# A change to a kernel

A Trainium2 kernel in raw Bass. Each change is traced through the code before it is run; then its result is given, and at the end why.

## The inputs

From the reference program:

~~~python
D_MODEL = 2048
BATCH = 1
SEQ = 512
DEPTH = 1
SB_HEADS = 8
SB_HEAD_DIM = 128
SB_WIDTH = SB_HEADS * SB_HEAD_DIM
SB_BLOCK = 128
HG_HEADS = 8
HG_KEY_DIM = 128
HG_VAL_DIM = 128
HG_K_WIDTH = HG_HEADS * HG_KEY_DIM
HG_V_WIDTH = HG_HEADS * HG_VAL_DIM
HG_CHUNK = 64
IN_COLS = 3 * SB_WIDTH + 2 * HG_K_WIDTH + 2 * HG_V_WIDTH + 2 * D_MODEL
D_FF = 5632
CONV_WIDTH = 3
EPS = 1e-6
kernel_name = "hybrid_stickbreaking_hgrn2_convffn"
_drawn_inputs = setup_inputs
def setup_inputs(seed: int = 0) -> dict:
    key = jax.random.key(seed)
    ks = jax.random.split(key, 16)
    f32 = jnp.float32
    nrm = lambda k, shape, s: jax.random.normal(k, shape, f32) * s
    return {
        "x": nrm(ks[0], (BATCH, SEQ, D_MODEL), 1.0),
        "g_mix": 1.0 + nrm(ks[1], (DEPTH, D_MODEL), 0.02),
        "w_in": nrm(ks[2], (DEPTH, D_MODEL, IN_COLS), D_MODEL ** -0.5),
        "g_q": 1.0 + nrm(ks[3], (DEPTH, SB_HEAD_DIM), 0.02),
        "g_k": 1.0 + nrm(ks[4], (DEPTH, SB_HEAD_DIM), 0.02),
        "lb_logits": nrm(ks[5], (DEPTH + 1, HG_K_WIDTH), 0.5),
        "g_hg_out": 1.0 + nrm(ks[6], (DEPTH, HG_VAL_DIM), 0.02),
        "p_a": nrm(ks[7], (DEPTH, SB_WIDTH, D_MODEL), SB_WIDTH ** -0.5),
        "p_b": nrm(ks[8], (DEPTH, HG_V_WIDTH, D_MODEL), HG_V_WIDTH ** -0.5),
        "w_o": nrm(ks[9], (DEPTH, D_MODEL, D_MODEL), D_MODEL ** -0.5),
        "g_ffn": 1.0 + nrm(ks[10], (DEPTH, D_MODEL), 0.02),
        "w_up": nrm(ks[11], (DEPTH, D_MODEL, 2 * D_FF), D_MODEL ** -0.5),
        "conv_w": nrm(ks[12], (DEPTH, CONV_WIDTH, 2 * D_FF), CONV_WIDTH ** -0.5),
        "conv_b": nrm(ks[13], (DEPTH, 2 * D_FF), 0.02),
        "w_down": nrm(ks[14], (DEPTH, D_FF, D_MODEL), D_FF ** -0.5),
    }
def setup_inputs(seed=0):
    import zlib
    import numpy as np
    out = dict(_drawn_inputs(seed))
    spreads = {}
    factors = {'g_mix': 4.102,
     'g_q': 28.393,
     'g_k': 26.674,
     'lb_logits': 2.908,
     'g_hg_out': 8.0,
     'g_ffn': 13.263,
     'conv_b': 13.085}
    for name, (base, spread) in spreads.items():
        noise = np.random.default_rng([zlib.crc32(name.encode()), seed]).standard_normal(out[name].shape)
        drawn = base * np.exp(spread * noise) if base else spread * noise
        out[name] = __import__('jax').numpy.asarray(drawn.astype(out[name].dtype))
    for name, factor in factors.items():
        out[name] = (out[name] * factor).astype(out[name].dtype)
    return out
~~~

## The kernel

This version passes the check below. Parts that the changes do not touch are left out, as marked.

~~~python
import numpy as np
import concourse.bass as bass
from concourse import mybir
F32 = mybir.dt.float32
F32R = mybir.dt.float32r
I32 = mybir.dt.int32
ALU = mybir.AluOpType
ACT = mybir.ActivationFunctionType
P = 128
SEQ = 512
DM = 2048
KT = DM // P
HEADS = 8
FF = 5632
FT = FF // P
# ... lines 16 to 23 left out
LEVELS = 7
HEAD_UNITS = 22
HEAD_TILES = 11
HEADS_PER_BODY = 2
BODY1 = HEADS_PER_BODY * HEAD_UNITS
UNITS1 = HEADS * HEAD_UNITS
# ... lines 30 to 50 stand in the diff
            (A22, T4, 2, 0), (S1, T1, 2, 1), (S3, T3, 3, 0)]
DVE_STEPS4 = 7
TILES2 = HEADS * HEAD_TILES
TILES3 = TILES2 + 2 * KT
ROW = [0, 512, 896, 1152, 1280]
P_MIX, P_FFN, P_CONV = 0, KT, 2 * KT
# ... lines 57 to 60 left out
NPAR = P_GQ + 3
EXP_LN_SET, SIGMOID_SET = 6, 2
DVE_STEPS1, ACT_STEPS1 = 110, 18
class Steps:
    def __init__(self, eng, sem):
        self.eng, self.sem, self.base, self.n = eng, sem, 0, 0
# ... lines 67 to 69 left out
    def wait(self, back=0):
        self.eng.wait_ge(self.sem, self.base + (self.n - back))
def build_program(nc, x_t, wstream, wslots, params, out_t):
    gates_dram = nc.dram_tensor("gates_scratch", (KT, 2, P, SEQ), F32, kind="Internal").ap()
    base = (nc.sbuf_base + 63) // 64 * 64
    T = SEQ * 4
    def sb(name, cols, at, dt=F32):
        return nc.alloc_sbuf_tensor_at(name, [P, cols], dt, offset=base + at)
# ... lines 78 to 81 left out
    R2 = R1 + 2 * KT * T
# ... lines 83 to 94 left out
    NZ = ROW[4]
# ... lines 96 to 100 left out
    at = R3 + 12 * NZ
    S = sb("S", NB * SEQ, at)
# ... lines 103 to 117 left out
    c0 = R4 + 12 * T
# ... lines 119 to 125 left out
    c1 = c0 + 24 * P + 4 * LEVELS * 64
# ... lines 127 to 129 left out
    w4_lo = [sb(f"w4_lo{j}", WC, a, F32R) for j, a in enumerate(ring_at)]
    w4_hi = [sb(f"w4_hi{j}", WC, a + 4 * WC, F32R) for j, a in enumerate(ring_at)]
# ... lines 132 to 138 left out
    t_raw = sb("t_raw", 4 * HALF, c0)
    assert c0 + 2 * T <= c1
    s_at = [R1 + 28 * K, R1 + 60 * K, R4 - 4 * T, R4 - 2 * T] + [R4 + 2 * T * j for j in range(4)]
    s_hi = [sb(f"s_hi{j}", SEQ, a, F32R) for j, a in enumerate(s_at)]
    s_raw = [sb(f"s_raw{j}", SEQ, a + T) for j, a in enumerate(s_at)]
    s_lo = [sb(f"s_lo{j}", SEQ, a + T, F32R) for j, a in enumerate(s_at)]
# ... lines 145 to 152 stand in the diff
    ones = sb("ones", P, c0)
    c0 += 4 * P
    par = sb("par", NPAR, c0)
    c0 = (c0 + 4 * NPAR + 31) // 32 * 32
    lb = sb("lb", 4 * HEADS, c0)
    c0 += 16 * HEADS
    gq_s = sb("gq_s", 1, c0)
    wait_cell = sb("wait_cell", 1, c0 + 32)
# ... lines 161 to 163 left out
    bank = [nc.alloc_psum_tensor(f"bank{j}", [P, SEQ], F32) for j in range(8)]
    Z = bank[2:6]
    misc_a, misc_b = bank[6], bank[7]
    BANKS2, BANKS3 = [2, 3, 4, 5], [6, 7]
    sem = nc.alloc_semaphore
# ... lines 169 to 177 left out
    sumsq_ready, rms_sum, rms_ms, rms_rs, rms_step = (
        sem(n) for n in ("sumsq_ready", "rms_sum", "rms_ms", "rms_rs", "rms_step"))
# ... lines 180 to 189 left out
    yb_ready = sem("yb_ready")
    gate_stored = [sem(f"gate_stored{j}") for j in range(2)]
    y_hi_ready, y_ready = sem("y_hi_ready"), sem("y_ready")
    gate_in = [sem(f"gate_in{j}") for j in range(2)]
    gate_sig, m_raw_ready, m_hi_ready, m_ready = (
        sem("gate_sig"), sem("m_raw_ready"), sem("m_hi_ready"), sem("m_ready"))
    xr_in = [sem(f"xr_in{j}") for j in range(2)]
    h_stored = [sem(f"h_stored{j}") for j in range(2)]
    h_sq_ready, v_raw_ready, t_step, t_ready, v_hi_ready, v_ready = (
        sem("h_sq_ready"), sem("v_raw_ready"), sem("t_step"), sem("t_ready"), sem("v_hi_ready"), sem("v_ready"))
    w4_in = [sem(f"w4_in{j}") for j in range(RING)]
    w4_step, w4_sums, w4_hi_ready, w4_ready, slot_done = (
        sem("w4_step"), sem("w4_sums"), sem("w4_hi_ready"), sem("w4_ready"), sem("slot_done"))
    p1_ready, up_out, first_out, a_ready, dve4_step = (
        sem("p1_ready"), sem("up_out"), sem("first_out"), sem("a_ready"), sem("dve4_step"))
    pad_ready, conv_start, conv_ready, silu_ready = (
# ... lines 206 to 226 stand in the diff
            return bass.AP(tensor=a.tensor, offset=a.offset, ap=[list(a.ap[0]), [SEQ + P, NB], [1, P]])
        return bass.AP(tensor=a.tensor, offset=a.offset + m,
                       ap=[list(a.ap[0]), [SEQ + P, NB], [2 * m, 64 // m], [1, m]])
    def halves(t, m, c=SEQ):
        return t[:, 0:c].rearrange("p (g two r) -> p g two r", two=2, r=m)
    LEVEL_AT = {0: (0, 0), 1: (0, 256), 2: (1, 0), 3: (1, 256), 4: (0, 0), 5: (0, 256), 6: (1, 0)}
    ROUND = [(0, 1, 2, 3), (4, 5, 6)]
    with nc.Block() as block:
        @block.sync
        def _(sp_):
            def load_unit(n, slot):
                sp_.dma_start(w_raw[slot][:, :], wstream[n, :, :]
                              if isinstance(n, int) else wstream[bass.ds(n, 1), :, :]
                              .rearrange("o p c -> (o p) c")).then_inc(w_in_slot[slot], 16)
# ... lines 241 to 261 left out
        def _(pool):
# ... lines 263 to 294 left out
            with pool.Fori(0, HEADS) as h:
                for k in range(4):
                    j, which = k % 2, k // 2
# ... lines 298 to 316 left out
            with pool.Fori(0, KT // 2 - 1) as r:
                for j in range(2):
                    pool.wait_ge(tile_out, r * 2 + (2 + TILES3 + j + 1))
                    pool.dma_start(cols(out_t, r * 2 + j), hb[j][:, :]).then_inc(h_stored[j], 16)
                    pool.dma_start(xr[j][:, :], cols(x_t, r * 2 + (j + 2))).then_inc(xr_in[j], 16)
            for j in range(2):
                c = KT - 2 + j
                pool.wait_ge(tile_out, 2 + TILES3 + c + 1)
# ... lines 325 to 341 stand in the diff
            def split_hi(n, slot, arrived):
                act.wait_ge(w_in_slot[slot], arrived)
                act.wait_ge(unit_done, n + 1)
                act.activation(w_hi[slot][:, :], w_raw[slot][:, :], ACT.Copy).then_inc(w_hi_ready, 1)
# ... lines 346 to 473 left out
            with act.Fori(0, KT // 2) as i:
                for c in range(2):
                    for p in range(2):
# ... lines 477 to 480 left out
                        if p == 1:
                            act.wait_ge(m_raw_ready, i * 2 + (c + 1))
                            act.activation(cols(m_hi, i * 2 + c), cols(m_raw, i * 2 + c),
                                           ACT.Copy).then_inc(m_hi_ready, 1)
            def tile3(c):
                i = c // 2
                act.wait_ge(tile_out, 2 + TILES3 + c + 1)
                if c % 2 == 0 and i >= 3:
                    act.wait_ge(v_ready, i - 2)
                at_ = SEQ * (1 - c % 2)
                act.activation(v_raw[i % 3][:, at_:at_ + SEQ], hb[c % 2][:, :], ACT.Copy,
                               scale=col(par, P_FFN + c)).then_inc(v_raw_ready, 1)
                act.activation(sq[:, :], hb[c % 2][:, :], ACT.Square).then_inc(h_sq_ready, 1)
            def hi_kp(i):
# ... lines 495 to 508 stand in the diff
                    split_ahead(START3, i, 4, p)
                    if p == 0 and 0 < i < 6:
                        hi_kp(i - 1)
                    if p % 2 == 1:
                        tile3(2 * i + p // 2)
            split_ahead(START3, KP - 1, 4, 0)
# ... lines 515 to 620 stand in the diff
            def split_lo(n, slot):
                dve.wait_ge(w_hi_ready, n + 1)
                dve.tensor_tensor(w_lo[slot][:, :], w_raw[slot][:, :], w_hi[slot][:, :].bitcast(F32),
# ... lines 624 to 632 left out
            dve.sem_inc(tile_out, 2)
# ... lines 634 to 894 left out
            def tile3(c):
                j, i = c % 2, c // 2
                done = START3 + 2 * c + 2 if i < KP - 1 else START4 - 1 + j
# ... lines 898 to 907 left out
            def t_sums(i):
                v = v_raw[i % 3]
                dve.wait_ge(v_raw_ready, 2 * i + 2)
                if i > 0:
                    dve.wait_ge(v_ready, i)
# ... lines 913 to 918 left out
            def lo_kp(i):
                dve.wait_ge(v_hi_ready, i + 1)
                dve.tensor_tensor(part(v_lo[i], 0, 3), part(v_raw[i % 3], 0, 3), part(v_hi[i], 0, 3).bitcast(F32),
                                  ALU.subtract)
                dve.tensor_tensor(part(v_lo[i], 3, 4), t_raw[:, :], part(v_hi[i], 3, 4).bitcast(F32),
# ... lines 924 to 934 stand in the diff
                                  blocks(w, 0).unsqueeze(1).broadcast_to((P, 2, P)),
                                  blocks(w, A22, 2).rearrange("p (a c) -> p a c", a=2),
                                  ALU.add).then_inc(w4_step, 1)
                dve.wait_ge(w4_step, u * 2 + 1)
# ... lines 939 to 949 stand in the diff
                for p in range(4):
                    split_ahead(START3, i, 4, p)
# ... lines 952 to 954 left out
                        lo_kp(i - 1)
                    if p == 3 and i < 6:
# ... lines 957 to 1011 stand in the diff
                    ins.then_inc(dve4_step, 1)
                elif which == 0:
# ... lines 1014 to 1110 stand in the diff
            def three(out, slot, kk, hi, lo, first, last):
                wh = w_hi[slot][:, kk * P:(kk + 1) * P]
                wl = w_lo[slot][:, kk * P:(kk + 1) * P]
                nc.tensor.matmul(out, wh, hi, start=first, stop=False)
                nc.tensor.matmul(out, wh, lo, start=False, stop=False)
                return nc.tensor.matmul(out, wl, hi, start=False, stop=last)
            def unit(n, slot, b, hi, lo, k0, first, last, ready=None, step=None, halfway=None):
                pe.wait_ge(w_ready, n + 1)
                for kk in range(UK):
                    if ready is not None and kk % step == 0:
                        pe.wait_ge(ready, (k0 + kk) // step + 1)
                    ins = three(bank[b][:, :], slot, kk, cols(hi, k0 + kk), cols(lo, k0 + kk),
# ... lines 1123 to 1125 left out
                ins.then_inc(unit_done, 1)
# ... lines 1127 to 1131 left out
            def to_tokens():
                for b in range(NB):
                    ins = nc.tensor.transpose(misc_b[:, b * P:(b + 1) * P], v_in[:, b * P:(b + 1) * P], ident[:, :])
                ins.then_inc(vt_done, 1)
            def mix(out):
                for b in range(NB):
                    ins = nc.tensor.matmul(out[:, b * P:SEQ], v_tok[:, b * P:(b + 1) * P],
# ... lines 1139 to 1228 left out
            def unit3(i, p, c, half):
                if half == 0:
                    pe.wait_ge(tile_out, i * 2 + (TILES3 + c + 1))
                pe.wait_ge(m_ready, UK * (half + 1))
                unit(i * 4 + (START3 + p), p, BANKS3[c], m_hi, m_lo, UK * half, half == 0, half == 1)
            with pe.Fori(0, KP - 1) as i:
                for p in range(4):
# ... lines 1236 to 1294 stand in the diff
def weight_stream(w_in, p_a, p_b, w_o):
    s = np.empty((START4, P, UC), np.float32)
# ... lines 1297 to 1299 left out
        order = [h, H + h, 2 * H + h, 4 * H + h, 3 * H + h, 5 * H + h, 6 * H + h,
                 7 * H + 2 * h, 7 * H + 2 * h + 1, 7 * H + KT + 2 * h, 7 * H + KT + 2 * h + 1]
# ... lines 1302 to 1305 left out
    s[START3:START4] = column_tiles(w_o).reshape(UNITS3, P, UC)
    s[START4 - 3], s[START4 - 2] = s[START4 - 2].copy(), s[START4 - 3].copy()
    return s
def slot_stream(w_up, w_down):
    s = np.empty((SLOTS, P, SC), np.float32)
# ... lines 1311 to 1323 stand in the diff
def kernel(x, g_mix, w_in, g_q, g_k, lb_logits, g_hg_out, p_a, p_b, w_o, g_ffn, w_up, conv_w, conv_b, w_down):
    import concourse.bacc as bacc
    from concourse.bass_utils import run_bass_kernel_spmd
    f = lambda a: np.asarray(a)
    x, g_mix, w_in, g_q, g_k, lb_logits, g_hg_out, p_a, p_b, w_o, g_ffn, w_up, conv_w, conv_b, w_down = map(
# ... lines 1329 to 1341 left out
    out = nc.dram_tensor("out_t", (P, KT * SEQ), F32, kind="ExternalOutput").ap()
# ... lines 1343 to 1345 left out
~~~

## The check

Each version is built for the chip and then run in the instruction-level simulator with its race detector on. The run must end, and the outputs must be finite and agree with the reference within bounds. A version can fail by a data race, a semaphore race, a deadlock, NaN or inf, wrong values, a read of memory that it has not written, or a refusal by the build. The simulator fills memory that was never written with NaN and refuses most reads of bytes that still belong to an earlier tile.

## Change 1, to the kernel above

~~~diff
--- before.py
+++ after.py
@@ -30,21 +30,42 @@
 UNITS2 = 2 * KT
 UNITS3 = 2 * KT
 GROUP = 4
-GROUPS = FT // GROUP
 START2 = UNITS1
 START3 = START2 + UNITS2
 START4 = START3 + UNITS3
 HALF = SEQ // 2
 KP = KT // 2
+CYCLE = KP + GROUP
 RING = 6
 SC = 4 * P
 WC = 7 * P
-CYCLE = KP + GROUP
-FIRST = GROUP * KP
-BODY = 2 * GROUP * CYCLE
-BODIES = (GROUPS - 1) // 2
-TAIL = FIRST + BODIES * BODY
-SLOTS = TAIL + KT
+GROUPS_F = [[0, 1]] + [list(range(4 * g + 2, 4 * g + 6)) for g in range(10)] + [[FT - 2, FT - 1]]
+STAGES, END_STAGES, END = 2, 8, 168
+def feed_forward_slots():
+    def down(g, cs):
+        return ("down", [(c, d0[g] + c) for c in cs], GROUPS_F[g])
+    slots, d0 = [], list(range(0, 11 * KT, KT)) + [0]
+    d0[11] = d0[10] + 12
+    for f in range(FT):
+        slots += [("up", f, kp) for kp in range(KP)]
+        if 2 <= f < 6:
+            slots += [down(0, range(4 * (f - 2) + 2 * j, 4 * (f - 2) + 2 * j + 2)) for j in range(2)]
+        elif f >= 6:
+            slots += [down((f - 2) // 4, [4 * ((f - 2) % 4) + j]) for j in range(4)]
+    slots += [down(10, [c]) for c in range(8, 12)]
+    slots += [down(11, [c, c + 1]) for c in range(0, KT, 2)]
+    d0[10] += KT
+    return slots + [down(10, [c]) for c in range(12, KT)]
+TABLE = feed_forward_slots()
+SLOTS = len(TABLE)
+LOOP0, BODY, LOOPS = 56, 96, 4
+LOOP_END = LOOP0 + LOOPS * BODY
+UPS = [sum(t[0] == "up" for t in TABLE[:n]) for n in range(SLOTS + 1)]
+START_F = [TABLE.index(("up", f, 0)) for f in range(FT)]
+assert SLOTS == 528 and TABLE[LOOP0] == ("up", 6, 0) and TABLE[LOOP_END] == ("up", 38, 0)
+DOWNS = sorted((d, c) for t in TABLE if t[0] == "down" for c, d in t[1])
+assert END == min(d for t in TABLE[START_F[-1] + CYCLE:] for c, d in t[1])
+assert [d for d, c in DOWNS] == list(range(len(GROUPS_F) * KT))
 S4, A12, A22, A11, S1, S3, S2 = range(7)
 B21, B22, B11, T1, T3, T2, T4 = range(7)
 PRODUCTS = [(A11, B11, 0, 0), (S2, T2, 0, 1), (A12, B21, 1, 0), (S4, B22, 1, 1),
@@ -145,8 +166,9 @@
     PAD = 2
     a_pad = [sb("a_gate", SEQ + PAD, tile[8]), sb("a_val", SEQ + PAD, tile[8] + T + 32)]
     y_gate, y_val = sb("y_gate", SEQ, tile[10] + 64), sb("y_val", SEQ, tile[11] + 64)
-    stage = [sb(f"stage{j}", SEQ, c0 + 64 + T * j) for j in range(2)]
-    assert c0 + 64 + 2 * T <= c1
+    stage = [sb(f"stage{j}", SEQ, c0 + 64 + T * j) for j in range(STAGES)]
+    assert c0 + 64 + STAGES * T <= c1
+    stage_end = [sb(f"stage_end{j}", SEQ, R2 + T * j) for j in range(END_STAGES)]
     u_sum, v_sum, g_sum = sb("u_sum", HALF, 28 * K), sb("v_sum", HALF, 29 * K), sb("g_sum", SEQ, 30 * K)
     r_tok4 = sb("r_tok4", SEQ, 46 * K)
     c0 = c1
@@ -206,21 +228,38 @@
         sem("pad_ready"), sem("conv_start"), sem("conv_ready"), sem("silu_ready"))
     s_raw_ready, s_hi_ready, s_ready = sem("s_raw_ready"), sem("s_hi_ready"), sem("s_ready")
     down_out = sem("down_out")
-    added = [sem(f"added{j}") for j in range(2)]
+    added = [sem(f"added{j}") for j in range(STAGES + END_STAGES)]
     stage_free = sem("stage_free")
     act_step, dve_step = sem("act_step"), sem("dve_step")
     def cols(t, j, n=SEQ):
         return t[:, bass.ds(j * n, n)] if not isinstance(j, int) else t[:, j * n:(j + 1) * n]
     def col(t, j):
         return t[:, bass.ds(j, 1)] if not isinstance(j, int) else t[:, j:j + 1]
-    def slot(i, c):
-        at_ = FIRST + c
-        up = (c < 0 or c % CYCLE < KP) and (not isinstance(i, int) or FIRST + i * BODY + c < TAIL)
-        return i * BODY + at_, at_ % RING, i * (BODY // RING) + (at_ // RING + 1), up
-    def up_before(i, c):
-        return i * (2 * GROUP * KP) + (FIRST + (c if c < 0 else c // CYCLE * KP + c % CYCLE))
-    def exists(i, c):
-        return not isinstance(i, int) or FIRST + i * BODY + c < SLOTS
+    def place(n):
+        if isinstance(n, int):
+            return n, n % RING, n // RING + 1
+        i, c = n
+        at_ = LOOP0 + c
+        return i * BODY + at_, at_ % RING, i * (BODY // RING) + (at_ // RING + 1)
+    def entry(n):
+        return TABLE[n] if isinstance(n, int) else TABLE[LOOP0 + n[1]]
+    def later(n, k):
+        return n + k if isinstance(n, int) else (n[0], n[1] + k)
+    def is_up(n):
+        return entry(n)[0] == "up"
+    def exists(n):
+        return not isinstance(n, int) or n < SLOTS
+    def ups_before(n):
+        return UPS[n] if isinstance(n, int) else n[0] * (UPS[LOOP0 + BODY] - UPS[LOOP0]) + UPS[LOOP0 + n[1]]
+    def group_of(n, f):
+        return f if isinstance(n, int) else n[0] * 8 + f
+    def stage_of(d):
+        if d < END:
+            return stage[d % STAGES], added[d % STAGES], 16 * (d // STAGES + 1)
+        j = (d - END) % END_STAGES
+        return stage_end[j], added[STAGES + j], 16 * ((d - END) // END_STAGES + 1)
+    def down_of(n, d):
+        return d if isinstance(n, int) else n[0] * 32 + d
     def diagonal(m):
         a = S[:, 0:1]
         if m == 0:
@@ -325,17 +364,20 @@
                 pool.dma_start(cols(out_t, c), hb[j][:, :]).then_inc(h_stored[j], 16)
             for j in range(2):
                 pool.wait_ge(h_stored[j], 16 * KT // 2)
-            pool.sem_inc(stage_free, 2)
-            for d in range(GROUPS * KT):
-                c = d % KT
+            pool.sem_inc(stage_free, STAGES)
+            seen = 0
+            for d, c in DOWNS:
+                buf, done, _ = stage_of(d)
                 pool.wait_ge(down_out, GROUP + d + 1)
-                pool.dma_start(out_t[:, c * SEQ:(c + 1) * SEQ], stage[d % 2][:, :],
-                               accum_op=ALU.add).then_inc(added[d % 2], 16)
-                if d > 0:
-                    pool.wait_ge(added[(d - 1) % 2], 16 * ((d - 1) // 2 + 1))
+                pool.dma_start(out_t[:, c * SEQ:(c + 1) * SEQ], buf[:, :], accum_op=ALU.add).then_inc(done, 16)
+                while seen < (d if d < END else d - END_STAGES + 2):
+                    _, done, value = stage_of(seen)
+                    pool.wait_ge(done, value)
                     pool.sem_inc(stage_free, 1)
-            for j in range(2):
-                pool.wait_ge(added[j], 16 * GROUPS * KT // 2)
+                    seen += 1
+            for d in range(seen, len(DOWNS)):
+                _, done, value = stage_of(d)
+                pool.wait_ge(done, value)
         @block.scalar
         def _(act):
             steps = Steps(act, act_step)
@@ -495,14 +537,14 @@
                 act.wait_ge(t_ready, i + 1)
                 act.activation(v_hi[i][:, 0:3 * HALF], v_raw[i % 3][:, 0:3 * HALF], ACT.Copy)
                 act.activation(v_hi[i][:, 3 * HALF:VC], t_raw[:, :], ACT.Copy).then_inc(v_hi_ready, 1)
-            def hi_slot(i, c):
-                if exists(i, c):
-                    n, ring, loads, up = slot(i, c)
-                    if up:
-                        act.wait_ge(w4_sums, up_before(i, c) + 1)
+            def hi_slot(n):
+                if exists(n):
+                    at_, ring, loads = place(n)
+                    if is_up(n):
+                        act.wait_ge(w4_sums, ups_before(n) + 1)
                     else:
                         act.wait_ge(w4_in[ring], loads * 16)
-                    width = WC if up else SC
+                    width = WC if is_up(n) else SC
                     act.activation(w4_hi[ring][:, 0:width], w4_raw[ring][:, 0:width], ACT.Copy).then_inc(w4_hi_ready, 1)
             for i in range(KP - 1):
                 for p in range(4):
@@ -515,106 +557,116 @@
             split_ahead(START3, KP - 1, 4, 1)
             act.wait_ge(unit_done, WSLOTS + START4 - 2)
             hi_kp(5)
-            hi_slot(0, -FIRST)
+            hi_slot(0)
             hi_kp(6)
-            hi_slot(0, 1 - FIRST)
+            hi_slot(1)
             tile3(KT - 2)
-            hi_slot(0, 2 - FIRST)
-            def p1_copy(i, fl):
-                act.wait_ge(slot_done, i * BODY + (FIRST + (fl * KP if fl < 0 else fl * CYCLE) + KP))
-                f = fl + GROUP
-                if fl >= 0:
-                    act.wait_ge(first_out, 2)
-                    act.wait_ge(up_out, i * (2 * GROUP) + (f - 2))
+            hi_slot(2)
+            def p1_copy(n, f):
+                act.wait_ge(slot_done, place(n)[0] - n_since(n, f))
+                if f > 1:
+                    act.wait_ge(first_out, 1)
+                    act.wait_ge(up_out, group_of(n, f - 1))
                 elif f > 0:
-                    act.wait_ge((first_out, up_out)[f % 2], (f + 1) // 2)
-                b0 = 4 * (f % 2) if fl < 0 else 0
+                    act.wait_ge(up_out, 1)
+                b0 = 4 * (f == 1)
                 act.activation(g_sum[:, 0:HALF], bank[b0][:, 0:HALF], ACT.Copy).then_inc(p1_ready, 1)
-            def conv_term(i, fl, which):
-                f = i * (2 * GROUP) + (fl + GROUP)
-                act.wait_ge(a_ready, f * 2 + (which + 1))
-                if not isinstance(f, int) or f > 0:
-                    act.wait_ge(s_raw_ready, f)
-                at_ = f * 4 + (P_CONV + 4 * FT * which)
+            def n_since(n, f):
+                return (n if isinstance(n, int) else LOOP0 + n[1]) - (START_F[f] + KP)
+            def conv_term(n, f, which):
+                fn = group_of(n, f)
+                act.wait_ge(a_ready, fn * 2 + (which + 1))
+                if f > 0:
+                    act.wait_ge(s_raw_ready, fn)
+                at_ = fn * 4 + (P_CONV + 4 * FT * which)
                 act.activation((y_gate, y_val)[which][:, :], a_pad[which][:, PAD:PAD + SEQ], ACT.Identity,
                                scale=col(par, at_ + 2), bias=col(par, at_ + 3)).then_inc(conv_start, 1)
-            def silu(i, fl):
-                act.wait_ge(conv_ready, i * (2 * GROUP) + (fl + GROUP + 1))
+            def silu(n, f):
+                act.wait_ge(conv_ready, group_of(n, f + 1))
                 act.activation(y_gate[:, :], y_gate[:, :], ACT.Silu).then_inc(silu_ready, 1)
-            def s_high(i, fl):
-                act.wait_ge(s_raw_ready, i * (2 * GROUP) + (fl + GROUP + 1))
-                k = (fl + GROUP) % 8
-                act.activation(s_hi[k][:, :], s_raw[k][:, :], ACT.Copy).then_inc(s_hi_ready, 1)
-            def take_down(i, c):
-                fl, ci = c // CYCLE, c % CYCLE - KP
-                if isinstance(i, int) and FIRST + i * BODY + c >= TAIL:
-                    d = FIRST + i * BODY + c - TAIL + (GROUPS - 1) * KT
+            def s_high(n, f):
+                act.wait_ge(s_raw_ready, group_of(n, f + 1))
+                act.activation(s_hi[f % 8][:, :], s_raw[f % 8][:, :], ACT.Copy).then_inc(s_hi_ready, 1)
+            def take_down(n):
+                act.wait_ge(slot_done, place(n)[0] + 1)
+                for c, d in entry(n)[1]:
+                    if d < END:
+                        act.wait_ge(stage_free, down_of(n, d + 1))
+                    elif d >= END + END_STAGES:
+                        act.wait_ge(stage_free, STAGES + d - END_STAGES + 1)
+                    act.activation(stage_of(d)[0][:, :], bank[GROUP + d % GROUP][:, :], ACT.Copy).then_inc(down_out, 1)
+            act.sem_inc(down_out, GROUP)
+            def position(n):
+                hi_slot(later(n, 3))
+                at_ = n if isinstance(n, int) else LOOP0 + n[1]
+                kind = TABLE[at_]
+                if kind[0] == "down":
+                    f = max(g for g in range(FT) if START_F[g] <= at_)
+                    q = at_ - START_F[f]
                 else:
-                    d = i * (8 * GROUP) + (GROUP * fl + ci)
-                j, b = (c % 2, 4 + c % 4)
-                act.wait_ge(slot_done, i * BODY + (FIRST + c + 1))
-                act.wait_ge(stage_free, d + 1)
-                act.activation(stage[j][:, :], bank[b][:, :], ACT.Copy).then_inc(down_out, 1)
-            act.sem_inc(down_out, GROUP)
-            for c in range(-FIRST, 0):
-                hi_slot(0, c + 3)
-                if c == -FIRST:
+                    f, q = kind[1], kind[2]
+                if at_ == 0:
                     tile3(KT - 1)
-                if c == 2 - FIRST:
+                if at_ == 2:
                     act.wait_ge(unit_done, WSLOTS + START4)
                     hi_kp(7)
-                if c == 6 - FIRST:
+                if at_ == 6:
                     inv_sqrt_start(rms_ms, 2, rms_rs)
-                fl, q = c // KP, c % KP
-                if fl > -GROUP:
+                if f in (1, 2) and q < KP:
                     if q == 0:
-                        p1_copy(0, fl - 1)
+                        p1_copy(n, f - 1)
                     if q == 2:
-                        if fl == 1 - GROUP:
+                        if f == 1:
                             for j in range(2):
                                 act.wait_ge(h_stored[j], 16 * KT // 2)
-                        conv_term(0, fl - 1, 0)
+                        conv_term(n, f - 1, 0)
                     if q == 3:
-                        conv_term(0, fl - 1, 1)
+                        conv_term(n, f - 1, 1)
                     if q == 4:
-                        silu(0, fl - 1)
+                        silu(n, f - 1)
                     if q == 7:
-                        s_high(0, fl - 1)
-            p1_copy(0, -1)
-            conv_term(0, -1, 0)
-            conv_term(0, -1, 1)
-            def body4(i):
+                        s_high(n, f - 1)
+                if f > 2:
+                    if q == 1:
+                        silu(n, f - 1)
+                    if q == 6:
+                        s_high(n, f - 1)
+                if 2 <= f < 6:
+                    if q == KP:
+                        p1_copy(n, f)
+                    if q == KP + 1:
+                        take_down(later(n, -1))
+                        conv_term(n, f, 0)
+                        conv_term(n, f, 1)
+                        take_down(n)
+                if 6 <= f < FT - 1:
+                    if q > KP:
+                        take_down(later(n, -1))
+                    if q == KP:
+                        p1_copy(n, f)
+                    if q == KP + 2:
+                        conv_term(n, f, 0)
+                    if q == KP + 3:
+                        conv_term(n, f, 1)
+                        take_down(n)
+                if f == FT - 1:
+                    if q == KP:
+                        p1_copy(n, f)
+                        conv_term(n, f, 0)
+                        conv_term(n, f, 1)
+                        silu(n, f)
+                    if q > KP:
+                        take_down(later(n, -1))
+                    if q == KP + 2:
+                        s_high(n, f)
+            for n in range(LOOP0):
+                position(n)
+            with act.Fori(0, LOOPS) as i:
                 for c in range(BODY):
-                    fl, q = divmod(c, CYCLE)
-                    hi_slot(i, c + 3)
-                    if q > KP:
-                        take_down(i, c - 1)
-                    if q == 1:
-                        silu(i, fl - 1)
-                    if q == 6:
-                        s_high(i, fl - 1)
-                    if q == KP:
-                        p1_copy(i, fl)
-                    if isinstance(i, int) and fl == 2 * GROUP - 1:
-                        if q == KP:
-                            conv_term(i, fl, 0)
-                            conv_term(i, fl, 1)
-                            silu(i, fl)
-                        if q == KP + 2:
-                            s_high(i, fl)
-                    else:
-                        if q == KP + 2:
-                            conv_term(i, fl, 0)
-                        if q == KP + 3:
-                            conv_term(i, fl, 1)
-                            take_down(i, c)
-            with act.Fori(0, BODIES - 1) as i:
-                body4(i)
-            body4(BODIES - 1)
-            for c in range(BODY, BODY + KT):
-                hi_slot(BODIES - 1, c + 3)
-                take_down(BODIES - 1, c - 1)
-            take_down(BODIES - 1, BODY + KT - 1)
+                    position((i, c))
+            for n in range(LOOP_END, SLOTS):
+                position(n)
+            take_down(SLOTS - 1)
         @block.vector
         def _(dve):
             steps = Steps(dve, dve_step)
@@ -924,11 +976,11 @@
                                   ALU.subtract).then_inc(v_ready, 1)
             def blocks(t, j, n=1):
                 return t[:, j * P:(j + n) * P]
-            def sums(i, c):
-                if not exists(i, c) or not slot(i, c)[3]:
+            def sums(n):
+                if not exists(n) or not is_up(n):
                     return
-                n, ring, loads, up = slot(i, c)
-                u = up_before(i, c)
+                at_, ring, loads = place(n)
+                u = ups_before(n)
                 w = w4_raw[ring]
                 dve.wait_ge(w4_in[ring], loads * 16)
                 dve.tensor_tensor(blocks(w, S1, 2).rearrange("p (a c) -> p a c", a=2),
@@ -939,11 +991,11 @@
                 dve.tensor_tensor(blocks(w, S2), blocks(w, S1), blocks(w, A11), ALU.add).then_inc(w4_step, 1)
                 dve.wait_ge(w4_step, u * 2 + 2)
                 dve.tensor_tensor(blocks(w, S4), blocks(w, A12), blocks(w, S2), ALU.add).then_inc(w4_sums, 1)
-            def lo_slot(i, c):
-                if exists(i, c):
-                    n, ring, loads, up = slot(i, c)
-                    width = WC if up else SC
-                    dve.wait_ge(w4_hi_ready, n + 1)
+            def lo_slot(n):
+                if exists(n):
+                    at_, ring, loads = place(n)
+                    width = WC if is_up(n) else SC
+                    dve.wait_ge(w4_hi_ready, at_ + 1)
                     dve.tensor_tensor(w4_lo[ring][:, 0:width], w4_raw[ring][:, 0:width],
                                       w4_hi[ring][:, 0:width].bitcast(F32), ALU.subtract).then_inc(w4_ready, 1)
             for i in range(KP - 1):
@@ -957,55 +1009,55 @@
                         t_sums(i)
             split_ahead(START3, KP - 1, 4, 0)
             split_ahead(START3, KP - 1, 4, 1)
-            sums(0, -FIRST)
+            sums(0)
             lo_kp(5)
             t_sums(6)
-            sums(0, 1 - FIRST)
-            lo_slot(0, -FIRST)
+            sums(1)
+            lo_slot(0)
             lo_kp(6)
             tile3(KT - 2)
-            sums(0, 2 - FIRST)
-            lo_slot(0, 1 - FIRST)
-            def combine(i, fl):
-                f = i * (2 * GROUP) + (fl + GROUP)
-                b0 = 4 * (fl % 2) if fl < 0 else 0
-                dve.wait_ge(p1_ready, f + 1)
+            sums(2)
+            lo_slot(1)
+            def combine(n, f):
+                fn = group_of(n, f)
+                b0 = 4 * (f == 1)
+                dve.wait_ge(p1_ready, fn + 1)
                 dve.tensor_tensor(u_sum[:, :], bank[b0][:, HALF:SEQ], g_sum[:, 0:HALF],
                                   ALU.subtract).then_inc(dve4_step, 1)
-                dve.wait_ge(dve4_step, f * DVE_STEPS4 + 1)
+                dve.wait_ge(dve4_step, fn * DVE_STEPS4 + 1)
                 dve.tensor_tensor(v_sum[:, :], u_sum[:, :], bank[b0 + 3][:, 0:HALF],
                                   ALU.subtract).then_inc(dve4_step, 1)
                 dve.scalar_tensor_tensor(out=g_sum[:, HALF:SEQ], in0=bank[b0 + 2][:, HALF:SEQ], scalar=-1.0,
                                          in1=u_sum[:, :], op0=ALU.mult, op1=ALU.subtract).then_inc(dve4_step, 1)
-            def take_up(i, fl):
-                f = i * (2 * GROUP) + (fl + GROUP)
-                b0 = 4 * (fl % 2) if fl < 0 else 0
-                dve.wait_ge(dve4_step, f * DVE_STEPS4 + 2)
+            def take_up(n, f):
+                fn = group_of(n, f)
+                b0 = 4 * (f == 1)
+                dve.wait_ge(dve4_step, fn * DVE_STEPS4 + 2)
                 dve.tensor_tensor(a_pad[1][:, PAD:PAD + SEQ].rearrange("p (a c) -> p a c", a=2),
                                   v_sum[:, :].unsqueeze(1).broadcast_to((P, 2, HALF)),
                                   bank[b0 + 2][:, :].rearrange("p (a c) -> p a c", a=2), ALU.add).then_inc(dve4_step, 1)
-                dve.wait_ge(dve4_step, f * DVE_STEPS4 + 3)
+                dve.wait_ge(dve4_step, fn * DVE_STEPS4 + 3)
                 dve.tensor_tensor(a_pad[0][:, PAD:PAD + SEQ], bank[b0 + 1][:, :], g_sum[:, :],
-                                  ALU.add).then_inc((up_out, first_out)[int(fl < 0 and fl % 2 == 1)], 1)
-            def normalise(i, fl):
-                f = i * (2 * GROUP) + (fl + GROUP)
-                if fl >= 0:
-                    dve.wait_ge(up_out, i * (2 * GROUP) + (fl + 3))
+                                  ALU.add).then_inc(first_out if f == 1 else up_out, 1)
+            def normalise(n, f):
+                fn = group_of(n, f)
+                if f == 1:
+                    dve.wait_ge(first_out, 1)
                 else:
-                    dve.wait_ge((up_out, first_out)[fl % 2], (fl + GROUP) // 2 + 1)
+                    dve.wait_ge(up_out, group_of(n, max(f, 1)))
                 dve.tensor_tensor(a_pad[0][:, PAD:PAD + SEQ], a_pad[0][:, PAD:PAD + SEQ], r_tok4[:, :],
                                   ALU.mult).then_inc(a_ready, 1)
-                dve.wait_ge(dve4_step, f * DVE_STEPS4 + 4)
+                dve.wait_ge(dve4_step, fn * DVE_STEPS4 + 4)
                 dve.tensor_tensor(a_pad[1][:, PAD:PAD + SEQ], a_pad[1][:, PAD:PAD + SEQ], r_tok4[:, :],
                                   ALU.mult).then_inc(a_ready, 1)
-            def conv_tap(i, fl, which, tap):
-                f = i * (2 * GROUP) + (fl + GROUP)
-                y, at_ = (y_gate, y_val)[which], f * 4 + (P_CONV + 4 * FT * which)
+            def conv_tap(n, f, which, tap):
+                fn = group_of(n, f)
+                y, at_ = (y_gate, y_val)[which], fn * 4 + (P_CONV + 4 * FT * which)
                 if tap == 1:
-                    dve.wait_ge(conv_start, f * 2 + (which + 1))
-                    dve.wait_ge(a_ready, f * 2 + (which + 1))
+                    dve.wait_ge(conv_start, fn * 2 + (which + 1))
+                    dve.wait_ge(a_ready, fn * 2 + (which + 1))
                 else:
-                    dve.wait_ge(dve4_step, f * DVE_STEPS4 + (5 + which))
+                    dve.wait_ge(dve4_step, fn * DVE_STEPS4 + (5 + which))
                 ins = dve.scalar_tensor_tensor(out=y[:, :], in0=a_pad[which][:, PAD - 2 + tap:PAD - 2 + tap + SEQ],
                                                scalar=col(par, at_ + tap), in1=y[:, :], op0=ALU.mult, op1=ALU.add)
                 if tap == 1:
@@ -1014,97 +1066,101 @@
                     ins.then_inc(conv_ready, 1)
                 else:
                     ins.then_inc(dve4_step, 1)
-            def product(i, fl):
-                f = i * (2 * GROUP) + (fl + GROUP)
-                dve.wait_ge(silu_ready, f + 1)
-                dve.wait_ge(dve4_step, f * DVE_STEPS4 + 7)
-                dve.tensor_tensor(s_raw[(fl + GROUP) % 8][:, :], y_gate[:, :], y_val[:, :],
+            def product(n, f):
+                fn = group_of(n, f)
+                dve.wait_ge(silu_ready, fn + 1)
+                dve.wait_ge(dve4_step, fn * DVE_STEPS4 + 7)
+                dve.tensor_tensor(s_raw[f % 8][:, :], y_gate[:, :], y_val[:, :],
                                   ALU.mult).then_inc(s_raw_ready, 1)
-            def s_low(i, fl):
-                k = (fl + GROUP) % 8
-                dve.wait_ge(s_hi_ready, i * (2 * GROUP) + (fl + GROUP + 1))
+            def s_low(n, f):
+                k = f % 8
+                dve.wait_ge(s_hi_ready, group_of(n, f + 1))
                 dve.tensor_tensor(s_lo[k][:, :], s_raw[k][:, :], s_hi[k][:, :].bitcast(F32),
                                   ALU.subtract).then_inc(s_ready, 1)
-            for c in range(-FIRST, 0):
-                sums(0, c + 3)
-                lo_slot(0, c + 2)
-                fl, q = c // KP, c % KP
-                if c == -FIRST:
+            def position(n):
+                sums(later(n, 3))
+                lo_slot(later(n, 2))
+                at_ = n if isinstance(n, int) else LOOP0 + n[1]
+                f = max(g for g in range(FT) if START_F[g] <= at_)
+                q = at_ - START_F[f]
+                if at_ == 0:
                     tile3(KT - 1)
                     steps.wait()
                     dve.tensor_copy(tmp[:, :], og[:, :]).then_inc(sumsq_ready, 1)
-                if c == 1 - FIRST:
+                if at_ == 1:
                     t_sums(7)
                     dve.wait_ge(sumsq_ready, 2)
                     dve.memset(a_pad[0][:, 0:PAD], 0.0)
                     dve.memset(a_pad[1][:, 0:PAD], 0.0).then_inc(pad_ready, 1)
-                if c == 3 - FIRST:
+                if at_ == 3:
                     lo_kp(7)
-                if c == 6 - FIRST:
+                if at_ == 6:
                     token_mean(2, bank[7])
-                if c == 7 - FIRST:
+                if at_ == 7:
                     token_factor(2, r_tok4[:, :])
                     dve.wait_ge(pad_ready, 1)
                     for j in range(2):
                         dve.wait_ge(h_stored[j], 16 * KT // 2)
-                if fl > -GROUP:
+                if f in (1, 2):
                     if q == 0:
-                        combine(0, fl - 1)
+                        combine(n, f - 1)
                     if q == 1:
-                        take_up(0, fl - 1)
+                        take_up(n, f - 1)
                     if q == 2:
-                        normalise(0, fl - 1)
+                        normalise(n, f - 1)
                     if q == 3:
-                        conv_tap(0, fl - 1, 0, 1)
+                        conv_tap(n, f - 1, 0, 1)
                     if q == 4:
-                        conv_tap(0, fl - 1, 0, 0)
+                        conv_tap(n, f - 1, 0, 0)
                     if q == 5:
-                        conv_tap(0, fl - 1, 1, 1)
-                        conv_tap(0, fl - 1, 1, 0)
+                        conv_tap(n, f - 1, 1, 1)
+                        conv_tap(n, f - 1, 1, 0)
                     if q == 6:
-                        product(0, fl - 1)
+                        product(n, f - 1)
                     if q == 7:
-                        s_low(0, fl - 1)
-            combine(0, -1)
-            take_up(0, -1)
-            normalise(0, -1)
-            def body4(i):
+                        s_low(n, f - 1)
+                if f > 2:
+                    if q < 2:
+                        conv_tap(n, f - 1, 0, 1 - q)
+                    if 2 <= q < 4:
+                        conv_tap(n, f - 1, 1, 3 - q)
+                    if q == 5:
+                        product(n, f - 1)
+                    if q == 7:
+                        s_low(n, f - 1)
+                if 2 <= f < 6:
+                    if q == KP:
+                        combine(n, f)
+                        take_up(n, f)
+                    if q == KP + 1:
+                        normalise(n, f)
+                if 6 <= f < FT - 1:
+                    if q == KP:
+                        combine(n, f)
+                    if q == KP + 1:
+                        take_up(n, f)
+                    if q == KP + 2:
+                        normalise(n, f)
+                if f == FT - 1:
+                    if q == KP:
+                        combine(n, f)
+                        take_up(n, f)
+                        normalise(n, f)
+                        conv_tap(n, f, 0, 1)
+                        conv_tap(n, f, 0, 0)
+                    if q == KP + 1:
+                        conv_tap(n, f, 1, 1)
+                        conv_tap(n, f, 1, 0)
+                        product(n, f)
+                    if q == KP + 3:
+                        s_low(n, f)
+            for n in range(LOOP0):
+                position(n)
+            with dve.Fori(0, LOOPS) as i:
                 for c in range(BODY):
-                    fl, q = divmod(c, CYCLE)
-                    sums(i, c + 3)
-                    lo_slot(i, c + 2)
-                    if q < 2:
-                        conv_tap(i, fl - 1, 0, 1 - q)
-                    if 2 <= q < 4:
-                        conv_tap(i, fl - 1, 1, 3 - q)
-                    if q == 5:
-                        product(i, fl - 1)
-                    if q == 7:
-                        s_low(i, fl - 1)
-                    if q == KP:
-                        combine(i, fl)
-                    if isinstance(i, int) and fl == 2 * GROUP - 1:
-                        if q == KP:
-                            take_up(i, fl)
-                            normalise(i, fl)
-                            conv_tap(i, fl, 0, 1)
-                            conv_tap(i, fl, 0, 0)
-                        if q == KP + 1:
-                            conv_tap(i, fl, 1, 1)
-                            conv_tap(i, fl, 1, 0)
-                            product(i, fl)
-                        if q == KP + 3:
-                            s_low(i, fl)
-                    else:
-                        if q == KP + 1:
-                            take_up(i, fl)
-                        if q == KP + 2:
-                            normalise(i, fl)
-            with dve.Fori(0, BODIES - 1) as i:
-                body4(i)
-            body4(BODIES - 1)
-            for c in range(BODY, BODY + KT):
-                lo_slot(BODIES - 1, c + 2)
+                    position((i, c))
+            for n in range(LOOP_END, SLOTS):
+                position(n)
         @block.tensor
         def _(pe):
             pe.sem_inc(unit_done, WSLOTS)
@@ -1236,59 +1292,57 @@
                     unit3(i, p, p // 2, p % 2)
             for p in range(4):
                 unit3(KP - 1, p, p % 2, p // 2)
-            def up_slot(i, c, kp, b0):
-                n, ring, loads, up = slot(i, c)
-                pe.wait_ge(w4_ready, n + 1)
+            def up_slot(n):
+                _, f, kp = entry(n)
+                at_, ring, loads = place(n)
+                if f == 0:
+                    pe.wait_ge(v_ready, kp + 1)
+                if f == 1 and kp == 0:
+                    pe.wait_ge(rms_ms, 2)
+                if f > 1 and kp == 0:
+                    pe.wait_ge(up_out, group_of(n, f - 1))
+                pe.wait_ge(w4_ready, at_ + 1)
                 for w, x, b, half in PRODUCTS:
-                    out = bank[b0 + b][:, half * HALF:(half + 1) * HALF]
+                    out = bank[4 * (f == 1) + b][:, half * HALF:(half + 1) * HALF]
                     wh, wl = (t[ring][:, w * P:(w + 1) * P] for t in (w4_hi, w4_lo))
                     xh, xl_ = (t[kp][:, x * HALF:(x + 1) * HALF] for t in (v_hi, v_lo))
                     nc.tensor.matmul(out, wh, xh, start=kp == 0 and half == 0, stop=False, skip_group_check=True)
                     nc.tensor.matmul(out, wh, xl_, start=False, stop=False, skip_group_check=True)
                     ins = nc.tensor.matmul(out, wl, xh, start=False, stop=kp == KP - 1, skip_group_check=True)
                 ins.then_inc(slot_done, 1)
-            def down_slot(i, c, b, parity, d):
-                n, ring, loads, up = slot(i, c)
-                pe.wait_ge(down_out, d + 1)
-                pe.wait_ge(w4_ready, n + 1)
-                for kk in range(GROUP):
-                    wh, wl = (t[ring][:, kk * P:(kk + 1) * P] for t in (w4_hi, w4_lo))
-                    sh, sl = s_hi[parity * GROUP + kk][:, :], s_lo[parity * GROUP + kk][:, :]
-                    nc.tensor.matmul(bank[b][:, :], wh, sh, start=kk == 0, stop=False)
-                    nc.tensor.matmul(bank[b][:, :], wh, sl, start=False, stop=False)
-                    ins = nc.tensor.matmul(bank[b][:, :], wl, sh, start=False, stop=kk == GROUP - 1)
+            def down_slot(n):
+                _, tiles, fs = entry(n)
+                at_, ring, loads = place(n)
+                pe.wait_ge(first_out, 1)
+                pe.wait_ge(s_ready, group_of(n, fs[-1] + 1))
+                pe.wait_ge(w4_ready, at_ + 1)
+                for j, (c, d) in enumerate(tiles):
+                    pe.wait_ge(down_out, down_of(n, d + 1))
+                    out = bank[GROUP + d % GROUP][:, :]
+                    for k, f in enumerate(fs):
+                        kk = j * len(fs) + k
+                        wh, wl = (t[ring][:, kk * P:(kk + 1) * P] for t in (w4_hi, w4_lo))
+                        sh, sl = s_hi[f % 8][:, :], s_lo[f % 8][:, :]
+                        nc.tensor.matmul(out, wh, sh, start=k == 0, stop=False)
+                        nc.tensor.matmul(out, wh, sl, start=False, stop=False)
+                        ins = nc.tensor.matmul(out, wl, sh, start=False, stop=f == fs[-1])
                 ins.then_inc(slot_done, 1)
-            for c in range(-FIRST, 0):
-                f, kp = divmod(c + FIRST, KP)
-                if f == 0:
-                    pe.wait_ge(v_ready, kp + 1)
-                if c == KP - FIRST:
-                    pe.wait_ge(rms_ms, 2)
-                if f >= 2 and kp == 0:
-                    pe.wait_ge((up_out, first_out)[f % 2], 1)
-                up_slot(0, c, kp, 4 * (f % 2))
-                if c == 3 - FIRST:
+            def slot4(n):
+                if is_up(n):
+                    up_slot(n)
+                else:
+                    down_slot(n)
+                if isinstance(n, int) and n == 3:
                     pe.wait_ge(tile_out, 2 + TILES3 + KT)
                     pe.wait_ge(sumsq_ready, 2)
                     sum_squares(bank[7], tmp[:, :]).then_inc(rms_sum, 1)
-            def body4(i):
+            for n in range(LOOP0):
+                slot4(n)
+            with pe.Fori(0, LOOPS) as i:
                 for c in range(BODY):
-                    fl, q = divmod(c, CYCLE)
-                    if q == 0:
-                        pe.wait_ge(up_out, i * (2 * GROUP) + (fl + GROUP - 2))
-                    if q < KP:
-                        up_slot(i, c, q, 0)
-                    else:
-                        if q == KP:
-                            pe.wait_ge(first_out, 2)
-                            pe.wait_ge(s_ready, i * (2 * GROUP) + (GROUP + fl // GROUP * GROUP))
-                        down_slot(i, c, GROUP + q - KP, fl // GROUP, i * (8 * GROUP) + (GROUP * fl + q - KP))
-            with pe.Fori(0, BODIES - 1) as i:
-                body4(i)
-            body4(BODIES - 1)
-            pe.wait_ge(s_ready, FT)
-            for c in range(KT):
-                down_slot(BODIES - 1, BODY + c, GROUP + c % 4, (GROUPS - 1) % 2, (GROUPS - 1) * KT + c)
+                    slot4((i, c))
+            for n in range(LOOP_END, SLOTS):
+                slot4(n)
 def column_tiles(w):
     k, n = w.shape
     return w.reshape(k // UC, UK, P, n // P, P).transpose(3, 0, 2, 1, 4).reshape(n // P, k // UC, P, UC)
@@ -1311,13 +1365,12 @@
     up = w_up.reshape(KP, 2, P, 2, FT, P).transpose(4, 0, 2, 3, 1, 5)
     a11, a12, a21, a22 = up[..., 0, 0, :], up[..., 0, 1, :], up[..., 1, 0, :], up[..., 1, 1, :]
     up = np.concatenate([a21, a12, a22, a11], axis=-1)
-    down = w_down.reshape(GROUPS, GROUP, P, KT, P).transpose(0, 3, 2, 1, 4).reshape(GROUPS * KT, P, SC)
-    for f in range(FT):
-        at = f * KP if f < GROUP else FIRST + (f - GROUP) * CYCLE
-        s[at:at + KP] = up[f]
-        if f >= GROUP:
-            s[at + KP:at + CYCLE] = down[(f - GROUP) * GROUP:(f - GROUP + 1) * GROUP]
-    s[TAIL:] = down[(GROUPS - 1) * KT:]
+    down = w_down.reshape(FT, P, KT, P).transpose(1, 0, 2, 3)
+    for n, slot in enumerate(TABLE):
+        if slot[0] == "up":
+            s[n] = up[slot[1], slot[2]]
+        else:
+            s[n] = np.concatenate([down[:, f, c] for c, d in slot[1] for f in slot[2]], axis=1)
     return s
 def channels(a):
     return a.reshape(-1, P).T
~~~

### Trace

1. Hunks in order.
- Constants: `GROUPS_F` (12 groups), `TABLE`, `LOOP0, BODY, LOOPS = 56, 96, 4`, `END = 168`.
- Memory: `stage_end`, eight SEQ tiles at `R2`.
- Helpers: `added` grows to 10 semaphores; `place`, `entry`, `ups_before`, `group_of`, `stage_of`, `down_of`.
- Pool: accumulating stores over `DOWNS`, with a lagging `seen`.
- ACT: `hi_slot`, `p1_copy`, `conv_term`, `take_down`, `position`.
- DVE: `sums`, `lo_slot`, `combine`, `take_up`, `normalise`, `position`; `first_out` now only for f == 1.
- PE: `up_slot`, `down_slot` with one or two output tiles, `slot4`.
- Host: `slot_stream` packs from `TABLE`.

2. Table by hand. f=0,1 give 16 slots. f=2..5 give 10 each, reaching 56. f=6..43 give 12 each, reaching 512. Then 4 + 8 + 4 gives 528. `TABLE[56]` is up 6; 440 = 56+384 is up 38. `START_F[43]` = 500, so the `END` assertion looks from 512, whose first entry is `down(10,[8])` with d = 168. The assertions hold. SLOTS was 32+480+16 = 528 before too, so the unprinted loader sees the same count, and RING and SC are unchanged.

3. Values of d. Groups 0..9 take 0..159. Group 10 takes c=0..11 at 160..171. `d0[11] = d0[10] + 12` is 172, so group 11 takes c=0..15 at 172..187. After `d0[10] += KT`, group 10 takes c=12..15 at 188..191. The sequence is 0..191 in slot order, but column 12 appears at 184 and again at 188. That spacing is kept for step 10.

4. Ring and look-ahead. 96 is a multiple of 6, so `place((i,c))` gives the right ring index and loads = 16i + at_//6 + 1. In the loop c+3 reaches 98, table entry 154, an up; the true entry after the last trip is 442, also an up. Before the loop ACT has cast through slot 58 and its c=0 casts 59; after it, n=440 casts 443. DVE lines up likewise. `ups_before` adds 64 per trip, which equals 8 f's of 8 slots.

5. Does `up_out` keep its meaning? It is incremented for f=0 and then every f≥2, so after `take_up(f)` with f≥2 its value is f. The first use of banks 0-3 by f=2 waits 1, which is f=0. f=3 waits 2, which is f=2. Middle trip i=2, local 6: waits 16+5 = 21, which is `take_up(21)`. `normalise` with `max(f, 1)` waits 1 for f=0 and f otherwise; f=1 uses `first_out`. `p1_copy(2)` waits both `first_out` 1 and `up_out` 1, protecting `g_sum`. The counts agree.

6. Banks. f=1 uses 4-7, released by `first_out`; `down_slot` waits `first_out` 1 before its first tile. A later tile d uses bank 4+d%4 and waits `down_out` ≥ d+1. With 4 seeded, that is the evacuation of d-4. For a pair 172,173 those are 168,169, both in earlier slots, so the two-tile slot does not wait for itself. A slot increments `slot_done` once, and `take_down` waits it before copying both tiles.

7. s buffers. Group [2..5] is read at f=6..9; buffer 2 is rewritten by `product(10)` at f=11, q=5, behind `p1_copy(10)`, whose `slot_done` threshold lies beyond every down of f=9. Group [0,1] is read at f=2..5, and `product(8)` comes at f=9. At the end group 10 uses 6,7,0,1 and group 11 uses 2,3, and nothing is written after f=43. `s_ready` is `group_of(n, fs[-1]+1)`: 2 for the first, 8i+6 for local group 1, 44 for group 11. DVE gives the 44th at slot position 511, before PE slot 516.

8. Ordering across engines at f=43. ACT position 508 waits a_ready and conv_ready, which DVE gives at its 508. DVE's `lo_slot(510)` there needs ACT's cast from position 507. `product(43)` follows silu at 509, and `s_high` sits at ACT 510 before DVE 511. For f=2, `combine(1)` to `s_low(1)` finish by position 23 and the first down is slot 24. No cycle is formed.

9. Packing and release. `kk = j * len(fs) + k` matches the concatenation order of c outer, f inner; both kinds of down entry give four 128-column blocks. `take_down(d)` for d≥176 waits `stage_free` ≥ d-5, so seen ≥ d-7, which covers the add of d-8, the previous user of that `stage_end` tile. Pool after d-1 reaches the limit d-7, so the wait is satisfiable; d=191 needs seen 184 and gets it after 190. Each buffer has its own `added` semaphore, so fills by two transfers in flight do not occur. What lies at `R2` late in the kernel is in left-out lines, and is not guessed.

10. Are two adds to one column of `out_t` ordered? Before the change each pass waited the add d-1, so at most about two adds were open and columns repeated at distance 16. Now the loop bound is `d - END_STAGES + 2`, that is d-6. c=0: 160 then 172; by then seen=167, so 160 is awaited. c=8: 168 then 180; after 179 the bound is 173, so 168 is awaited. c=11: 171 then 183; after 182 the bound is 176, fine. c=12: 184 then 188; after d=187 the bound is 181, so only adds 0..180 are awaited before `pool.dma_start` of 188 is issued.

11. Could another path order 184 before 188? Pool's wait is `down_out` ≥ 193, from ACT's `take_down(188)`. That waits `stage_free` ≥ 183, meaning seen ≥ 181: adds through 180. PE's waits on `down_out` concern ACT copies, not DMA completion. So nothing waits `added` of 184 before 188 reads and writes `out_t[:, 12*SEQ:13*SEQ]`. The same holds for 185/189, 186/190 and 187/191. The final waits come after all issues.

12. Does sharing the Pool queue help? The Trainium skill's DMA page states that two DMAs through the same engine or queue are not ordered, and that an accumulating DMA reads its destination and writes it later, so an overlapping write can be lost unless the earlier semaphore is awaited. The two sources are different `stage_end` tiles, and the conflict is on the DRAM destination.

13. Forecast. The loop arithmetic, banks, s buffers and packing close. The one fault that follows from printed lines is the unordered pair of read-modify-writes on columns 12..15 of `out_t`, from moving group 10's last four tiles behind group 11 while up to seven adds stay open. A data race in DRAM is expected to be reported first. Lost sums would be only its consequence. The remaining doubt is whether the detector treats same-queue transfers as ordered, and the unseen contents at `R2`.

Verdict before the run: it fails with a data race (chance of passing: 27 in 100).

### Result

The version failed with a data race.

~~~text
RaceCondition: Single-core race (core 0)
READ(out_t) without proper synchronization with prior op WRITE(out_t) that updates added2 to 48, but this READ only waited on added2 >= 32. Both are SDMA packets (numbered per (queue, engine) ring, over the whole run, in the order their producers registered them): prior is packets on SWDGE queue 0 (qPoolDynamic) engines 0,1,2,3,4,5,6,7,8,9,10,11,12,13,14,15 (#265 on engine 0); current is packets on SWDGE queue 0 (qPoolDynamic) engines 0,1,2,3,4,5,6,7,8,9,10,11,12,13,14,15 (#269 on engine 0): same ring (engine 0), but no packet from #265 up to (not including) #269 carries DMB, and a bit on the  [cut]
Prior Instruction I-1234 :  PL DMACopy wait:S[down_out]>=189 out=[dt.float32@out_t_set+6144:[[8192, 128], [1, 512]]] in=[dt.float32@stage_end0_177_set:[[512, 128], [1, 512]]] queue=qPoolDynamic mode=Copy oob_is_err=True cce_op=AluOpType.add single_packet=False ant_dge_precooked=False  update:S[added2]+=16
Current Instruction I-1250 :  PL DMACopy wait:S[down_out]>=193 out=[dt.float32@out_t_set+6144:[[8192, 128], [1, 512]]] in=[dt.float32@stage_end4_181_set:[[512, 128], [1, 512]]] queue=qPoolDynamic mode=Copy oob_is_err=True cce_op=AluOpType.add single_packet=False ant_dge_precooked=False  update:S[added6]+=16
~~~

## Trying a fix

Steps 10 and 11 found this. Prior I-1234 is the add of d = 184, which raises added2 to 48; current I-1250 is d = 188, with only added2 >= 32 covered. Both name out_t+6144, column 12. The repair must await the add of d - 4 before each of 188 to 191.

~~~diff
--- before.py
+++ after.py
@@ -370,4 +370,7 @@
                 buf, done, _ = stage_of(d)
                 pool.wait_ge(down_out, GROUP + d + 1)
+                if d >= len(DOWNS) - GROUP:
+                    _, prior, value = stage_of(d - GROUP)
+                    pool.wait_ge(prior, value)
                 pool.dma_start(out_t[:, c * SEQ:(c + 1) * SEQ], buf[:, :], accum_op=ALU.add).then_inc(done, 16)
                 while seen < (d if d < END else d - END_STAGES + 2):
~~~

For d = 188 to 191 the new wait asks 48 on added2 to added5, raised by the adds 184 to 187, already issued. No further add uses those semaphores, and Pool depends on no other engine there, so no deadlock follows. Other columns repeat at distance 12 or 16 and stay covered. The `seen` count and `stage_free` are untouched. A later fault in the last tiles or wrong values could still be hidden. Chance of passing: 88 in 100.

The patched version passed the check.

The run confirms that waiting for the add of d - 4 closes the race and that no fault it hid remains in the simulator; the patched version was not run on a chip. The patch cures the fault. It gives up the overlap of each of the last four adds with the add four before it. "Pool depends on no other engine there" holds for the new wait alone: `down_out`, one line above, comes from ACT. No other printed place needs mending.

## Why change 1 failed

The deciding rule is in the Trainium skill's DMA page: an accumulate reads its destination and writes it later, and a shared ring does not order the later one's read after the earlier one's write. Before the change the add d-1 was awaited after each issue, and a column recurred 16 adds apart, so an earlier add to it was always awaited. On a chip, a sum can be lost; not run.

The trace in hindsight. Steps 10 and 11 decided it, and step 12 supplied the rule. The recount gives the same 528 slots, `stage_free` ≥ 183 and, before the issue of 188, seven open adds, 181 to 187. The result settles the doubt about same-queue ordering for these adds: the detector does not accept it for a read after an earlier write. The other doubt, the contents at `R2`, rested on left-out lines; the patched version keeps `stage_end` there and passes, which clears it in the simulator only.

To carry over. When accumulating DMAs are reordered or more are left in flight, list, for each destination range, the pairs of DMA accesses of which at least one is an add, and check that the earlier one's completion semaphore is awaited before the later is issued; a separate source buffer does not order them, and a shared queue does not order the later one's read after the earlier one's write.
